# A change to a kernel

A Trainium2 kernel in Tile. Each change is traced through the code before it is run; then its result is given, and at the end why.

## The inputs

From the reference program:

~~~python
D_MODEL = 1024
BATCH = 1
SEQ = 512
DEPTH = 2
GRID_W = 64
CTX_LEN = 256
EPS = 1e-6
N_MOD = 9
D_FF = 2816
D_CONV = 512
CONV_W = 3
MLA_HEADS = 8
MLA_NOPE = 64
MLA_ROPE = 32
MLA_V = 64
MLA_Q_RANK = 256
MLA_KV_RANK = 128
MLA_SCALE = (MLA_NOPE + MLA_ROPE) ** -0.5
ROPE_BASE = 10000.0
Q_BLOCK = 128
EVEN_Q_START = 3 * D_CONV
EVEN_KV_START = EVEN_Q_START + MLA_Q_RANK
D_EVEN_IN = EVEN_KV_START + MLA_KV_RANK + MLA_ROPE
D_EVEN_OUT = D_CONV + MLA_HEADS * MLA_V
HGRN_HEADS = 8
HGRN_EXPAND = 128
D_HGRN = HGRN_HEADS * HGRN_EXPAND
HGRN_SCALE = HGRN_EXPAND ** -0.5
HGRN_CHUNK = 64
D_ODD_IN = 5 * D_HGRN
N_EVEN = (DEPTH + 1) // 2
N_ODD = DEPTH // 2
kernel_name = "hybrid_conv_mla_hgrn2_macaron_dit"
_drawn_inputs = setup_inputs
def setup_inputs(seed: int = 0) -> dict:
    key = jax.random.key(seed)
    ks = jax.random.split(key, 22)
    def nrm(k, shape, scale=1.0):
        return jax.random.normal(k, shape, jnp.float32) * scale
    def w(k, shape, fan_in, scale=1.0):
        return nrm(k, shape, scale * fan_in ** -0.5)
    def gain(k, shape):
        return 1.0 + nrm(k, shape, 0.02)
    return {
        "x": nrm(ks[0], (BATCH, SEQ, D_MODEL)),
        "c": nrm(ks[1], (BATCH, D_MODEL)),
        "ctx": nrm(ks[2], (BATCH, CTX_LEN, D_MODEL)),
        "c_ctx": nrm(ks[3], (D_MODEL,)),
        "ada_w": w(ks[4], (DEPTH, D_MODEL, N_MOD * D_MODEL), D_MODEL, 0.5),
        "ada_b": nrm(ks[5], (DEPTH, N_MOD * D_MODEL), 0.02),
        "norm_g": gain(ks[6], (DEPTH, 3, D_MODEL)),
        "ffn_w1": w(ks[7], (DEPTH, 2, D_MODEL, D_FF), D_MODEL),
        "ffn_w3": w(ks[8], (DEPTH, 2, D_MODEL, D_FF), D_MODEL),
        "ffn_w2": w(ks[9], (DEPTH, 2, D_FF, D_MODEL), D_FF),
        "even_w_in": w(ks[10], (N_EVEN, D_MODEL, D_EVEN_IN), D_MODEL),
        "even_conv_w": w(ks[11], (N_EVEN, CONV_W, D_CONV), CONV_W),
        "mla_q_norm_g": gain(ks[12], (N_EVEN, MLA_Q_RANK)),
        "mla_w_uq": w(ks[13], (N_EVEN, MLA_Q_RANK, MLA_HEADS * (MLA_NOPE + MLA_ROPE)), MLA_Q_RANK),
        "mla_kv_norm_g": gain(ks[14], (N_EVEN, MLA_KV_RANK)),
        "mla_w_ukv": w(ks[15], (N_EVEN, MLA_KV_RANK, MLA_HEADS * (MLA_NOPE + MLA_V)), MLA_KV_RANK),
        "even_w_out": w(ks[16], (N_EVEN, D_EVEN_OUT, D_MODEL), D_EVEN_OUT),
        "odd_w_in": w(ks[17], (N_ODD, D_MODEL, D_ODD_IN), D_MODEL),
        "hgrn_lb_logits": nrm(ks[18], (DEPTH, 2, D_HGRN), 0.1),
        "hgrn_g_norm_g": gain(ks[19], (N_ODD, HGRN_EXPAND)),
        "odd_w_out": w(ks[20], (N_ODD, D_HGRN, D_MODEL), D_HGRN),
        "final_norm_g": gain(ks[21], (D_MODEL,)),
    }
def setup_inputs(seed=0):
    import zlib
    import numpy as np
    out = dict(_drawn_inputs(seed))
    spreads = {}
    factors = {'ctx': 4.694,
     'norm_g': 3.933,
     'mla_q_norm_g': 23.147,
     'mla_kv_norm_g': 24.458,
     'hgrn_lb_logits': 3.88,
     'hgrn_g_norm_g': 54.945,
     'final_norm_g': 7.603}
    for name, (base, spread) in spreads.items():
        noise = np.random.default_rng([zlib.crc32(name.encode()), seed]).standard_normal(out[name].shape)
        drawn = base * np.exp(spread * noise) if base else spread * noise
        out[name] = __import__('jax').numpy.asarray(drawn.astype(out[name].dtype))
    for name, factor in factors.items():
        out[name] = (out[name] * factor).astype(out[name].dtype)
    return out
~~~

## The kernel

This version passes the check below. Parts that the changes do not touch are left out, as marked.

~~~python
from contextlib import ExitStack
import numpy as np
import concourse.bass as bass
import concourse.tile as tile
from concourse import mybir
F32 = mybir.dt.float32
F32R = mybir.dt.float32r
I32 = mybir.dt.int32
AF = mybir.ActivationFunctionType
ALU = mybir.AluOpType
AX = mybir.AxisListType
P = 128
D = 1024
KD = 8
SEQ = 512
CTX = 256
TOK = SEQ + CTX
DFF = 2816
NF = DFF // P
EPS = 1e-6
NMOD = 9
HEADS = 8
MLA_SCALE = (64 + 32) ** -0.5
HG_SCALE = 128 ** -0.5
CH2 = [(0, 384), (384, 384)]
CHX = [(0, 512)]
CHX2 = [(0, 256), (256, 256)]
# ... lines 28 to 31 left out
PK_LB = PK_FG + 8
# ... lines 33 to 37 left out
def segs(c0, w):
    out = []
    if c0 < SEQ:
        e = min(c0 + w, SEQ)
        out.append((0, c0, e - c0, 0))
    if c0 + w > SEQ:
# ... lines 44 to 59 stand in the diff
        self.n += 1
        return f"{s}_{self.n}"
    def psum(self, to, **bufs):
        self.psm = {
            tag: to.enter_context(self.tc.tile_pool(
                name=self.name(f"ps{tag}"), bufs=n, reuse_waits="tile", space=bass.MemoryType.PSUM))
            for tag, n in bufs.items()
        }
    def mm_ps(self, tag="mm"):
        return self.psm[tag].tile([P, 512], F32, tag=tag, name=self.name(tag))
    def aux_ps(self):
        return self.psa.tile([P, 512], F32, tag="aux", name=self.name("aux"))
    def unit(self, src, w=1024):
        nc = self.nc
        raw = self.rawp.tile([P, 1024], F32, tag="raw", name=self.name("raw"))
        nc.sync.dma_start(out=raw[:, :w], in_=src)
        hl = self.whl.tile([P, 2, 1024], F32R, tag="whl", name=self.name("whl"))
        self.split(hl[:, 0, :w], hl[:, 1, :w], raw[:, :w])
        return hl
# ... lines 79 to 89 stand in the diff
        self.pk = c.tile([P, PK_N], F32, name="pk")
        nc.sync.dma_start(out=self.pk, in_=t["pk"])
        self.ident = c.tile([P, P], F32, name="ident")
        nc.sync.dma_start(out=self.ident, in_=t["ident"])
        self.xs = [c.tile([P, KD, SEQ], F32, name="xx"), c.tile([P, KD, CTX], F32, name="xc")]
# ... lines 95 to 109 left out
        self.mT = [c.tile([P, 2, 72], F32, name=f"mT{l}") for l in range(2)]
        self.sp = [[c.tile([P, 2, KD], F32, name=f"sp{l}{j}") for j in range(3)] for l in range(2)]
        self.gh = [[c.tile([P, 2, KD], F32, name=f"gh{l}{j}") for j in range(2)] for l in range(2)]
    def load_x(self):
        nc, t = self.nc, self.t
        c = CH2[0][1]
        for k in range(0, KD, 4):
            nc.sync.dma_start(out=self.xs[0][:, k:k + 4, :c], in_=t["xT"][:, k:k + 4, 0:c])
    def load_rest(self):
        nc, t = self.nc, self.t
        c = CH2[0][1]
        nc.sync.dma_start(out=self.xs[0][:, :, c:], in_=t["xT"][:, :, c:SEQ])
        nc.sync.dma_start(out=self.xs[1], in_=t["xT"][:, :, SEQ:TOK])
    def ada_round(self, l, r, ps=None):
        nc, t = self.nc, self.t
        ncol = 2048 if r < 4 else 1024
        w = ncol // 4
        nq = w // P
        ps = self.aux_ps() if ps is None else ps
        for k in range(KD):
            for c0 in range(0, ncol, 1024):
                raw = self.adap.tile([P, 1024], F32, tag="ada", name=self.name("ada"))
                nc.sync.dma_start(
                    out=raw, in_=t["ada_w"][l, k * P:(k + 1) * P, 2048 * r + c0:2048 * r + c0 + 1024])
                for i in range(1024 // w):
                    g = c0 // w + i
                    nc.tensor.matmul(
# ... lines 137 to 143 stand in the diff
            nc.tensor.transpose(pt[:, q * P:(q + 1) * P], sb[:, q * P:(q + 1) * P], self.ident)
        b0 = 16 * r
        ptv = pt[:, :w].rearrange("p (q g c) -> p c g q", q=nq, g=4)
        bias = self.pk[:, PK_ADAB + 72 * l + b0:PK_ADAB + 72 * l + b0 + 4 * nq]
        for cond in range(2):
            nc.vector.tensor_tensor(
                out=self.mT[l][:, cond, b0:b0 + 4 * nq].rearrange("p (g q) -> p g q", g=4),
                in0=ptv[:, cond],
                in1=bias.rearrange("p (g q) -> p g q", g=4),
                op=ALU.add,
            )
    def ada_sp(self, l, j):
        g = self.pk[:, PK_NG + (3 * l + j) * 8:PK_NG + (3 * l + j) * 8 + 8]
        for cond in range(2):
            self.nc.vector.scalar_tensor_tensor(
                out=self.sp[l][j][:, cond, :], in0=self.mT[l][:, cond, (3 * j + 1) * 8:(3 * j + 2) * 8],
                scalar=1.0, in1=g, op0=ALU.add, op1=ALU.mult,
            )
    def ada_gh(self, l, j):
        m = 2 if j == 0 else 8
        self.nc.vector.tensor_scalar(
            out=self.gh[l][j], in0=self.mT[l][:, :, m * 8:(m + 1) * 8], scalar1=0.5, scalar2=None,
            op0=ALU.mult,
        )
    def rstd_bcast(self, acc, w, d):
        nc = self.nc
        nt = w // P
# ... lines 171 to 176 left out
        nc.vector.tensor_scalar(
            out=ms[:, :nt], in0=ss[:, :nt], scalar1=EPS, scalar2=None, op0=ALU.add
        )
        rs = self.small.tile([P, 4], F32, tag="rs", name=self.name("rs"))
# ... lines 181 to 187 stand in the diff
            )
        R = self.aux_ps()
        nc.tensor.matmul(
            R[:, :w], self.ones, dg[:, :nt, :].rearrange("p a b -> p (a b)"), start=True, stop=True
        )
# ... lines 193 to 201 stand in the diff
                )
            if k:
# ... lines 204 to 213 stand in the diff
                    scalar=self.sp[l][j][:, cond, k:k + 1], in1=R[:, off:off + n],
# ... lines 215 to 242 stand in the diff
        n = len(units)
        for c0, w in chunks:
            for d in range(KD):
                ps = self.mm_ps()
                for i, hl in enumerate(units):
                    bH, bL = rhs(i, c0, w)
                    self.mm3(
                        ps[:, :w], hl[:, 0, d * P:(d + 1) * P], hl[:, 1, d * P:(d + 1) * P],
                        bH, bL, i == 0, i == n - 1,
                    )
                for cond, o, m, off in segs(c0, w):
                    xv = self.xs[cond][:, d, o:o + m]
                    nc.vector.scalar_tensor_tensor(
                        out=xv, in0=ps[:, off:off + m], scalar=gate(cond, d), in1=xv,
                        op0=ALU.mult, op1=ALU.add,
# ... lines 258 to 309 stand in the diff
        gate = lambda cond, d: self.mT[0][:, cond, 40 + d:41 + d]
        with ExitStack() as st:
# ... lines 312 to 321 stand in the diff
            self.psum(psA, mm=6)
            with ExitStack() as inner:
                self.whl = pool("whl", 3, inner)
                work = pool("work", 2, inner)
                rope = work.tile([P, SEQ], F32, name="rope", bufs=1)
                nc.sync.dma_start(out=rope[64:128, :], in_=t["rope"])
                raws = [work.tile([P, TOK], F32, tag="latraw", name=f"latraw{i}", bufs=3) for i in range(3)]
                units = [self.unit(t["ein"][12 + i]) for i in range(3)]
                for c0, w in chunks:
                    for i, hl in enumerate(units):
                        ps = self.mm_ps()
                        self.proj(ps[:, :w], hl, u, c0, w)
                        nc.scalar.activation(out=raws[i][:, c0:c0 + w], in_=ps[:, :w], func=AF.Copy)
# ... lines 335 to 349 stand in the diff
                            )
                            self.split(cH[:, i, c0:c0 + w], cL[:, i, c0:c0 + w], tt[:, :w])
                hl = self.unit(t["ein"][15])
                krf = work.tile([P, TOK], F32, tag="qf", name="krf")
# ... lines 354 to 361 left out
                for i in range(4):
# ... lines 363 to 368 left out
                    gc = work.tile([P, TOK], F32, tag="qf", name=self.name("gc"))
# ... lines 370 to 381 left out
                    cv = work.tile([P, TOK], F32, tag="qf", name=self.name("cv"))
# ... lines 383 to 401 left out
                    pending = lambda _, c0, w, a=a: (a[:, 0, c0:c0 + w], a[:, 1, c0:c0 + w])
                self.down([self.unit(t["eout"][3])], pending, chunks, gate)
            (cqH, cqL, ckH, ckL) = lat
            work = pool("work", 2, st)
            inner = st.enter_context(ExitStack())
# ... lines 407 to 425 stand in the diff
                for c0, w in chunks:
                    ps = self.mm_ps()
                    for kt in range(2):
                        s = slice(256 * kt + hc, 256 * kt + hc + P)
# ... lines 430 to 449 left out
            def attend(hp, rng, qk, bT):
# ... lines 451 to 453 left out
                for qT, kT in qk:
                    pt_ = taken("PT", PTs)
                    PT.append(pt_)
                    for i in range(2):
                        q0 = rng * 256 + i * P
                        S = pss.tile([P, 2, 512], F32, tag="S", name=self.name("S"))
# ... lines 460 to 480 left out
                        for k0 in range(0, nk, 3):
# ... lines 482 to 486 left out
                            nc.scalar.activation(
                                out=pt_[:, k0:k0 + n, i * P:(i + 1) * P],
                                in_=pt[:, :n * P].rearrange("p (k q) -> p k q", k=n), func=AF.Copy)
                o = self.mm_ps("o")
                for k, kt in enumerate(kts):
# ... lines 492 to 498 stand in the diff
            hu = self.unit(t["uqk"][0], 768)
            nxt = [project(e, hu) for e in range(2)]
            psA.close()
            psB = st.enter_context(ExitStack())
            self.psum(psB, o=1, mm=1)
            pss = psB.enter_context(tc.tile_pool(
                name="pss", bufs=2, reuse_waits="tile", space=bass.MemoryType.PSUM))
# ... lines 506 to 525 left out
            self.whl = pool("whl", 4, st)
            units = [self.unit(t["eout"][4 + i]) for i in (2, 3, 0, 1)]
            order = [downs[i] for i in (2, 3, 0, 1)]
            self.down(units[:2], lambda i, c0, w: order[i](0, c0, w), chunks[:1], gate, after)
# ... lines 530 to 536 stand in the diff
            self.whl = pool("whl", 3)
            self.psum(st, mm=3, ds=2, o=1)
            one = pool("one", 1)
            work = pool("work", 1)
            lb = one.tile([P, 3, 16], F32, name="lb")
            lo, hi = (self.pk[:, PK_LB + 16 * l:PK_LB + 16 * l + 16] for l in range(2))
# ... lines 543 to 560 left out
            rst = one.tile([P, SEQ], F32, name="rst")
            nc.vector.memset(rst, 1.0)
            nc.vector.memset(rst.rearrange("p (n c) -> p n c", c=64)[:, :, 0:1], 0.0)
            one1 = self.ones[:, 0:1].to_broadcast([P, CTX])
# ... lines 565 to 581 stand in the diff
                for dr in range(2):
                    hl = self.unit(t["oin"][1 + dr, h])
                    for c0, w in CH2:
# ... lines 585 to 589 left out
                hl = self.unit(t["oin"][0, h])
# ... lines 591 to 594 left out
            def project_g(h, z):
                hl = self.unit(t["oin"][3, h])
                ps = self.mm_ps()
# ... lines 598 to 604 stand in the diff
            def gates(h, q, z):
                nc.scalar.activation(out=z[:, :2 * TOK], in_=z[:, :2 * TOK], func=AF.Sigmoid)
# ... lines 607 to 613 stand in the diff
                    nc.scalar.activation(
                        out=b[:, dr, :], in_=zv[:, dr, :], func=AF.Ln, scale=lb[:, 1, col], bias=lb[:, 0, col])
# ... lines 616 to 618 left out
                    for c0, n, r in ((0, SEQ, rst), (SEQ, CTX, one1)):
                        bv = b[:, dr, c0:c0 + n]
                        if dr == 1:
                            bv = bv[:, ::-1]
# ... lines 623 to 638 stand in the diff
                    nc.vector.tensor_tensor(
                        out=ke[:, 0:SEQ].rearrange("p (n c) -> p n c", c=64),
                        in0=kt.rearrange("p (n c) -> p n c", c=64),
# ... lines 642 to 644 left out
            def direction(dr, parts, v, o):
# ... lines 646 to 657 left out
                S = work.tile([P, P], F32, tag="S", name=self.name("S"), bufs=4)
# ... lines 659 to 677 left out
                for i, n in enumerate(order):
# ... lines 679 to 682 left out
                    if i < 7:
                        nS = work.tile([P, P], F32, tag="S", name=self.name("S"), bufs=4)
                        nc.vector.scalar_tensor_tensor(
# ... lines 686 to 694 stand in the diff
                ms = self.small.tile([P, 4], F32, tag="ms", name=self.name("ms"))
                nc.vector.tensor_scalar(
# ... lines 697 to 703 stand in the diff
                pt = self.aux_ps()
                for p in range(4):
                    sl = slice(p * P, (p + 1) * P)
# ... lines 707 to 713 stand in the diff
                return work.tile([P, 2 * TOK + SEQ], F32, tag="z", name=self.name("z"), bufs=2)
            zs, qs, vs, ready = {}, {}, {}, {}
# ... lines 716 to 725 left out
            for h in range(HEADS):
                v = vs[h // 2][:, :, (h % 2) * P:(h % 2 + 1) * P]
                o = self.mm_ps("o")
                for dr in range(2):
                    direction(dr, ready[h][dr], v, o)
                if h in late:
                    project_g(h, zs[h])
# ... lines 733 to 739 stand in the diff
                    vs[h // 2 + 1] = values(h // 2 + 1)
                if h + 2 < HEADS:
# ... lines 742 to 746 left out
    def final(self):
        nc, t = self.nc, self.t
        y = []
# ... lines 750 to 800 stand in the diff
def _cols(a):
    return a.reshape(-1, P).T
# ... lines 803 to 835 left out
    last = np.concatenate([np.zeros((D, 64), np.float32), kr, kr[:, partner]], 1)
# ... lines 837 to 873 left out
~~~

## The check

Each version is built for the chip and then run in the instruction-level simulator with its race detector on. The run must end, and the outputs must be finite and agree with the reference within bounds. A version can fail by a data race, a semaphore race, a deadlock, NaN or inf, wrong values, a read of memory that it has not written, or a refusal by the build. The simulator fills memory that was never written with NaN and refuses most reads of bytes that still belong to an earlier tile. Tile gives a tile its slot at its first write; tiles of one tag take their slots in the order in which the code first writes them, while other ready work may be reordered; a deadlock over slots is found when the kernel is built.

## Change 1, to the kernel above

~~~diff
--- before.py
+++ after.py
@@ -44,16 +44,23 @@
         s = max(c0, SEQ)
         out.append((1, s - SEQ, c0 + w - s, s - c0))
     return out
+class Input:
+    def __init__(self, b):
+        self.t = [[b.slot([P, 2, TOK], F32R, f"u{z}") for _ in range(4)] for z in "HL"]
+    def hi(self, k, c0, w):
+        return self.t[0][k // 2][:, k % 2, c0:c0 + w]
+    def lo(self, k, c0, w):
+        return self.t[1][k // 2][:, k % 2, c0:c0 + w]
 class Builder:
     def __init__(self, tc, t, stack):
         self.tc, self.nc, self.t = tc, tc.nc, t
         nc = self.nc
         pool = lambda name, bufs, **k: stack.enter_context(tc.tile_pool(name=name, bufs=bufs, **k))
         self.const = pool("const", 1)
-        self.upool = pool("u", 2)
+        self.upool = pool("u", 14)
         self.rawp = pool("raw", 3)
         self.small = pool("small", 3)
-        self.tmp = pool("tmp", 2)
+        self.tmp = pool("tmp", 7)
         self.psa = pool("psa", 2, space=bass.MemoryType.PSUM)
         self.n = 0
     def name(self, s):
@@ -79,11 +86,11 @@
     def split(self, hi, lo, src):
         self.nc.scalar.activation(out=hi, in_=src, func=AF.Copy)
         self.nc.vector.tensor_tensor(out=lo, in0=src, in1=hi.bitcast(F32), op=ALU.subtract)
-    def mm3(self, out, aH, aL, bH, bL, start, stop):
-        nc = self.nc
-        nc.tensor.matmul(out, aH, bH, start=start, stop=False)
-        nc.tensor.matmul(out, aH, bL, start=False, stop=False)
-        nc.tensor.matmul(out, aL, bH, start=False, stop=stop)
+    def mm3(self, out, aH, aL, bH, bL, start, stop, more=False):
+        nc = self.nc
+        nc.tensor.matmul(out, aH, bH, start=start, stop=False, skip_group_check=more)
+        nc.tensor.matmul(out, aH, bL, start=False, stop=False, skip_group_check=more)
+        nc.tensor.matmul(out, aL, bH, start=False, stop=stop, skip_group_check=more)
     def setup(self):
         nc, t = self.nc, self.t
         c = self.const
@@ -137,7 +144,8 @@
                         ps[32 * g:32 * g + 32, :w], self.sc[:, k, :], raw[:, i * w:(i + 1) * w],
                         start=(k == 0), stop=(k == KD - 1),
                     )
-        sb = self.tmp.tile([P, 512], F32, tag="acc", name=self.name("adasb"))
+                yield
+        sb = self.tmp.tile([P, 512], F32, tag="t", name=self.name("adasb"))
         nc.vector.tensor_copy(sb[:, :w], ps[:, :w])
         pt = self.aux_ps() if l + r else self.mm_ps()
         for q in range(nq):
@@ -181,7 +189,7 @@
         nc.gpsimd.tensor_tensor(
             out=rs[:, :nt], in0=ms[:, :nt], in1=self.neghalf[:, :nt], op=ALU.pow
         )
-        dg = self.tmp.tile([P, 4, P], F32, tag="diag", name=self.name("diag"))
+        dg = self.tmp.tile([P, 4, P], F32, tag="diag", name=self.name("diag"), bufs=1)
         for i in range(nt):
             nc.vector.tensor_scalar(
                 out=dg[:, i, :], in0=self.ident, scalar1=rs[:, i:i + 1], scalar2=None, op0=ALU.mult
@@ -193,9 +201,9 @@
         return R
     def norm_stats(self, c0, w):
         nc = self.nc
-        acc = self.tmp.tile([P, 512], F32, tag="acc", name=self.name("acc"))
+        acc = self.tmp.tile([P, 512], F32, tag="t", name=self.name("acc"))
         for k in range(KD):
-            dst = acc if k == 0 else self.tmp.tile([P, 512], F32, tag="sq", name=self.name("sq"))
+            dst = acc if k == 0 else self.tmp.tile([P, 512], F32, tag="t", name=self.name("sq"))
             for cond, o, n, off in segs(c0, w):
                 nc.scalar.activation(
                     out=dst[:, off:off + n], in_=self.xs[cond][:, k, o:o + n], func=AF.Square
@@ -204,10 +212,10 @@
                 eng = nc.vector if k == KD - 1 else nc.gpsimd
                 eng.tensor_tensor(out=acc[:, :w], in0=acc[:, :w], in1=dst[:, :w], op=ALU.add)
         return self.rstd_bcast(acc, w, D)
-    def norm_apply(self, l, j, c0, w, R, uH, uL):
+    def norm_apply(self, l, j, c0, w, R, u):
         nc = self.nc
         for k in range(KD):
-            tt = self.tmp.tile([P, 512], F32, tag="nt", name=self.name("nt"))
+            tt = self.tmp.tile([P, 512], F32, tag="t", name=self.name("nt"))
             for cond, o, n, off in segs(c0, w):
                 nc.vector.scalar_tensor_tensor(
                     out=tt[:, off:off + n], in0=self.xs[cond][:, k, o:o + n],
@@ -215,28 +223,27 @@
                     op0=ALU.mult, op1=ALU.mult,
                 )
                 shift = self.mT[l][:, cond, 3 * j * 8 + k:3 * j * 8 + k + 1]
-                h = uH[:, k, c0 + off:c0 + off + n]
+                h = u.hi(k, c0 + off, n)
                 nc.scalar.activation(out=h, in_=tt[:, off:off + n], func=AF.Identity, bias=shift)
                 nc.vector.scalar_tensor_tensor(
-                    out=uL[:, k, c0 + off:c0 + off + n], in0=tt[:, off:off + n], scalar=shift,
+                    out=u.lo(k, c0 + off, n), in0=tt[:, off:off + n], scalar=shift,
                     in1=h.bitcast(F32), op0=ALU.add, op1=ALU.subtract,
                 )
-    def new_u(self):
-        return [self.upool.tile([P, KD, TOK], F32R, tag="u", name=self.name(f"u{z}")) for z in "HL"]
+    def slot(self, shape, dtype, name):
+        return self.upool.tile(shape, dtype, tag="u", name=self.name(name))
     def norm(self, l, j):
         u = []
         def after(c0, w):
             R = self.norm_stats(c0, w)
             if not u:
-                u.extend(self.new_u())
-            self.norm_apply(l, j, c0, w, R, *u)
+                u.append(Input(self))
+            self.norm_apply(l, j, c0, w, R, u[0])
         return u, after
     def proj(self, out, hl, u, c0, w):
-        uH, uL = u
         for k in range(KD):
             self.mm3(
                 out, hl[:, 0, k * P:(k + 1) * P], hl[:, 1, k * P:(k + 1) * P],
-                uH[:, k, c0:c0 + w], uL[:, k, c0:c0 + w], k == 0, k == KD - 1,
+                u.hi(k, c0, w), u.lo(k, c0, w), k == 0, k == KD - 1,
             )
     def down(self, units, rhs, chunks, gate, after=None):
         nc = self.nc
@@ -258,52 +265,219 @@
                     )
             if after is not None:
                 after(c0, w)
-    def ffn(self, l, s, u, after, chunks=CH2, fill=(), ends=None, before=None):
+    def t_(self, w):
+        return self.tmp.tile([P, 512], F32, tag="t", name=self.name("t"))[:, :w]
+    def halves(self, l, j, chs):
+        T = {}
+        def after(c0, w, R=None):
+            R = self.norm_stats(c0, w) if R is None else R
+            if not T:
+                T["f"] = [self.slot([P, 4, w], F32, "Tf") for _ in range(4)]
+                for n in ("11", "21", "1", "2", "22"):
+                    T[n] = [self.slot([P, 4, w], F32R, f"T{n}{z}") for z in "HL"]
+            (self.halves_first if c0 == 0 else self.halves_second)(l, j, c0, w, R, T)
+        return T, after
+    def modulated(self, l, j, k, c0, w, R, out):
+        nc = self.nc
+        tt = self.t_(w)
+        for cond, o, n, off in segs(c0, w):
+            nc.vector.scalar_tensor_tensor(
+                out=tt[:, off:off + n], in0=self.xs[cond][:, k, o:o + n],
+                scalar=self.sp[l][j][:, cond, k:k + 1], in1=R[:, off:off + n], op0=ALU.mult, op1=ALU.mult,
+            )
+            nc.scalar.activation(
+                out=out[:, off:off + n], in_=tt[:, off:off + n], func=AF.Identity,
+                bias=self.mT[l][:, cond, 3 * j * 8 + k:3 * j * 8 + k + 1])
+    def halves_first(self, l, j, c0, w, R, T):
+        for k in range(KD):
+            n, kk = ("11", k) if k < 4 else ("21", k - 4)
+            f = T["f"][k // 4][:, kk, :]
+            self.modulated(l, j, k, c0, w, R, f)
+            self.split(T[n][0][:, kk, :], T[n][1][:, kk, :], f)
+    def halves_second(self, l, j, c0, w, R, T):
+        nc = self.nc
+        b11, b21, b12, b22 = [[t[:, k, :] for k in range(4)] for t in T.pop("f")]
+        sub = lambda out, a, b: nc.gpsimd.tensor_tensor(out=out, in0=a, in1=b, op=ALU.subtract)
+        put = lambda n, k, f: self.split(T[n][0][:, k, :], T[n][1][:, k, :], f)
+        f = []
+        for k in range(4):
+            self.modulated(l, j, k, c0, w, R, b12[k])
+            f.append(self.t_(w))
+            sub(f[k], b12[k], b11[k])
+            put("1", k, f[k])
+        for k in range(4):
+            self.modulated(l, j, k + 4, c0, w, R, b22[k])
+            sub(f[k], b22[k], f[k])
+            put("2", k, f[k])
+            sub(f[k], b21[k], f[k])
+        T["3"] = [self.slot([P, 4, w], F32R, f"T3{z}") for z in "HL"]
+        for k in range(4):
+            f3 = self.t_(w)
+            sub(f3, b22[k], b12[k])
+            put("3", k, f3)
+            put("22", k, b22[k])
+        T["4"] = [self.slot([P, 4, w], F32R, f"T4{z}") for z in "HL"]
+        for k in range(4):
+            put("4", k, f[k])
+    def pair(self, src, f0):
+        out = []
+        for f in (f0, f0 + 1):
+            raw = self.rawp.tile([P, 1024], F32, tag="raw", name=self.name("raw"))
+            self.nc.sync.dma_start(out=raw, in_=src[f])
+            out.append(raw)
+        return out
+    def block(self, src):
+        hl = self.whl.tile([P, 2, 512], F32R, tag="whl", name=self.name("whl"))
+        self.split(hl[:, 0, :], hl[:, 1, :], src)
+        return hl
+    def seven(self, raws, T, w):
+        nc = self.nc
+        (a11, a12), (a21, a22) = [(r[:, :512], r[:, 512:]) for r in raws]
+        made = {}
+        def S(n, a, b, op):
+            if n not in made:
+                made[n] = self.sums.tile([P, 512], F32, tag="S", name=self.name("S"))
+                nc.gpsimd.tensor_tensor(out=made[n], in0=a, in1=b, op=op)
+            return made[n]
+        def left(n):
+            if n == 1:
+                return S(1, a21, a22, ALU.add)
+            if n == 2:
+                return S(2, S(1, a21, a22, ALU.add), a11, ALU.subtract)
+            if n == 3:
+                return S(3, a11, a21, ALU.subtract)
+            return S(4, a12, S(2, None, None, None), ALU.subtract)
+        src = {
+            "11": lambda: a11, "1": lambda: left(1), "2": lambda: left(2), "3": lambda: left(3),
+            "21": lambda: a12, "22": lambda: left(4), "4": lambda: a22,
+        }
+        def product(n, ps, start=True):
+            hl = self.block(src[n]())
+            tH, tL = T[n]
+            for k in range(4):
+                sl = slice(k * P, (k + 1) * P)
+                self.mm3(
+                    ps[:, :w], hl[:, 0, sl], hl[:, 1, sl], tH[:, k, :], tL[:, k, :], start and k == 0, k == 3,
+                    not start)
+        return product
+    def up(self, product, w, put, head):
+        nc = self.nc
+        add = lambda out, a, b: nc.vector.tensor_tensor(out=out, in0=a, in1=b, op=ALU.add)
+        c = self.mm_ps()
+        product("1", c)
+        b = self.mm_ps()
+        product("2", b)
+        U = self.t_(w)
+        add(U, head, b[:, :w])
+        d = self.mm_ps()
+        product("3", d)
+        V = self.t_(w)
+        add(V, U, c[:, :w])
+        product("22", c, False)
+        add(V, V, d[:, :w])
+        put(1, 1, V)
+        V = self.t_(w)
+        add(V, U, c[:, :w])
+        put(0, 1, V)
+        product("4", d, False)
+        add(U, U, d[:, :w])
+        put(1, 0, U)
+    def up_head(self, product, w, put):
+        a = self.mm_ps()
+        product("11", a)
+        keep = self.t_(w)
+        self.nc.scalar.activation(out=keep, in_=a[:, :w], func=AF.Copy)
+        product("21", a, False)
+        put(0, 0, a[:, :w])
+        return keep
+    def down2(self, items, c, chs, gate, after=None, step=None):
+        nc = self.nc
+        c0, w = chs[c]
+        for d in range(KD):
+            ps = self.mm_ps()
+            sl = slice((d % 4) * P, (d % 4) * P + P)
+            for i, (hl, g) in enumerate(items):
+                hl = hl[d // 4]
+                self.mm3(
+                    ps[:, :w], hl[:, 0, sl], hl[:, 1, sl], g[c][:, 0, :], g[c][:, 1, :], i == 0, i == len(items) - 1)
+            for cond, o, m, off in segs(c0, w):
+                xv = self.xs[cond][:, d, o:o + m]
+                nc.vector.scalar_tensor_tensor(
+                    out=xv, in0=ps[:, off:off + m], scalar=gate(cond, d), in1=xv, op0=ALU.mult, op1=ALU.add)
+            if step and d % 3 == 2:
+                step()
+        if after is not None:
+            after(c0, w)
+    def ffn(self, l, s, T, after, chs=CH2, fill=()):
         nc, t = self.nc, self.t
         fill = list(fill)
         gate = lambda cond, d: self.gh[l][s][:, cond, d:d + 1]
-        pending = None
-        G = 2
+        w = chs[0][1]
+        NG = NF // 2
+        def steps(todo):
+            for f in todo:
+                yield from f() or ()
+        todo = steps(fill)
+        per = 0
+        step = lambda: next(todo, None)
         with ExitStack() as st:
             self.psum(st, mm=6)
-            self.whl = st.enter_context(self.tc.tile_pool(name=self.name("whl"), bufs=7, reuse_waits="tile"))
-            gp = st.enter_context(self.tc.tile_pool(name=self.name("g"), bufs=4, reuse_waits="tile"))
+            pool = lambda name, bufs: st.enter_context(
+                self.tc.tile_pool(name=self.name(name), bufs=bufs, reuse_waits="tile"))
+            self.whl = pool("whl", 10 if not fill else 9)
+            gp = pool("g", 6)
+            self.sums = pool("sums", 3 if not fill else 2)
             if fill:
-                self.adap = st.enter_context(
-                    self.tc.tile_pool(name=self.name("ada"), bufs=5, reuse_waits="tile"))
-            ahead = {}
-            if before is not None:
-                ahead = {w: self.unit(t[w][l, s, 0]) for w in ("w1", "w3")}
-                before()
-            for f0 in range(0, NF, G):
-                last = f0 + G == NF
-                chs = (ends or chunks) if f0 == 0 else chunks
-                w1, w3 = [
-                    [ahead.pop(w) if w in ahead else self.unit(t[w][l, s, f]) for f in range(f0, f0 + G)]
-                    for w in ("w1", "w3")
-                ]
-                g = [
-                    gp.tile([P, 2, TOK], F32R, tag="g", name=self.name("g")) for _ in range(G)
-                ]
-                for c0, w in chs:
-                    for i in range(G):
-                        p1, p3 = self.mm_ps(), self.mm_ps()
-                        self.proj(p1[:, :w], w1[i], u, c0, w)
-                        sl = self.tmp.tile([P, 512], F32, tag="sq", name=self.name("sl"))
-                        nc.scalar.activation(out=sl[:, :w], in_=p1[:, :w], func=AF.Silu)
-                        self.proj(p3[:, :w], w3[i], u, c0, w)
-                        nc.vector.tensor_tensor(out=sl[:, :w], in0=sl[:, :w], in1=p3[:, :w], op=ALU.mult)
-                        self.split(g[i][:, 0, c0:c0 + w], g[i][:, 1, c0:c0 + w], sl[:, :w])
-                if pending is not None and not last:
-                    self.down(*pending, chunks, gate)
-                w2 = [self.unit(t["w2"][l, s, f]) for f in range(f0, f0 + G)]
-                rhs = lambda i, c0, w, g=g: (g[i][:, 0, c0:c0 + w], g[i][:, 1, c0:c0 + w])
+                self.adap = pool("ada", 2)
+            pending = None
+            def w2(n):
+                out = []
+                for r in self.pair(t["w2"][l, s], 2 * n):
+                    out.append([self.block(r[:, :512]), self.block(r[:, 512:])])
+                return out
+            for n in range(NG):
+                last = n == NG - 1
+                g = [[None, None] for _ in range(2)]
+                sl = {}
+                def first(i, c, x):
+                    y = x if x.space != bass.MemoryType.PSUM else self.t_(w)
+                    nc.scalar.activation(out=y, in_=x, func=AF.Silu)
+                    sl[i, c] = y
+                def second(i, c, x):
+                    y = sl[i, c]
+                    nc.vector.tensor_tensor(out=y, in0=y, in1=x, op=ALU.mult)
+                    self.split(g[i][c][:, 0, :], g[i][c][:, 1, :], y)
+                def room():
+                    for c in range(2):
+                        for i in range(2):
+                            g[i][c] = gp.tile([P, 2, w], F32R, tag="g", name=self.name("g"))
+                p1 = self.seven(self.pair(t["w1"][l, s], 2 * n), T, w)
+                if n == 0:
+                    room()
+                    h1 = self.up_head(p1, w, first)
+                    p3 = self.seven(self.pair(t["w3"][l, s], 0), T, w)
+                    h3 = self.up_head(p3, w, second)
+                    self.up(p1, w, first, h1)
+                    self.up(p3, w, second, h3)
+                else:
+                    self.up(p1, w, first, self.up_head(p1, w, first))
+                    items = [(hl, gg) for hl, gg in zip(w2(n - 1), pending)]
+                    self.down2(items, 0, chs, gate, step=step)
+                    if not last:
+                        self.down2(items, 1, chs, gate, step=step)
+                    room()
+                    p3 = self.seven(self.pair(t["w3"][l, s], 2 * n), T, w)
+                    self.up(p3, w, second, self.up_head(p3, w, second))
+                for _ in range(3):
+                    step()
                 if last:
-                    both = lambda i, c0, w, a=pending[1], b=rhs: a(i, c0, w) if i < G else b(i - G, c0, w)
-                    self.down(pending[0] + w2, both, ends or chunks, gate, after)
-                pending = (w2, rhs)
-                if fill:
-                    fill.pop(0)()
+                    now = [(hl, gg) for hl, gg in zip(w2(n), g)]
+                    self.down2(now, 0, chs, gate, after)
+                    items = [(hl, gg) for hl, gg in zip(w2(n - 1), pending)]
+                    self.down2(now + items, 1, chs, gate, after)
+                pending = g
+            for _ in todo:
+                pass
     def even_mixer(self, u, after):
         nc, t, tc = self.nc, self.t, self.tc
         chunks = CH2
@@ -312,10 +486,11 @@
             def pool(name, bufs, to):
                 return to.enter_context(tc.tile_pool(name=self.name(name), bufs=bufs, reuse_waits="tile"))
             one = pool("one", 1, st)
-            kTs = [one.tile([P, 2, TOK], F32R, name=f"kT{i}") for i in range(4)]
-            lat = [one.tile([P, n, TOK], F32R, name=f"lat{i}") for i, n in enumerate((2, 2, 1, 1))]
+            kTs = [self.slot([P, 2, TOK], F32R, "kT") for _ in range(4)]
+            lat = [self.slot([P, 2, TOK], F32R, "lat") for _ in range(2)]
+            lat += [one.tile([P, 1, TOK], F32R, name=f"lat{i}") for i in range(2)]
             def rotate(f, rope):
-                a = self.tmp.tile([P, SEQ], F32, tag="acc", name=self.name("rop"))
+                a = self.tmp.tile([P, SEQ], F32, tag="t", name=self.name("rop"))
                 nc.vector.tensor_tensor(out=a[64:128, :], in0=f[64:128, 0:SEQ], in1=rope[64:128, :], op=ALU.mult)
                 nc.vector.tensor_tensor(out=f[64:96, 0:SEQ], in0=a[64:96, :], in1=a[96:128, :], op=ALU.add)
             psA = st.enter_context(ExitStack())
@@ -335,15 +510,15 @@
                 for which, gcol, d, raw in ((0, PK_QG, 256, raws[:2]), (2, PK_KVG, 128, raws[2:])):
                     cH, cL = lat[which], lat[which + 1]
                     for c0, w in chunks:
-                        acc = self.tmp.tile([P, 512], F32, tag="acc", name=self.name("acc"))
+                        acc = self.tmp.tile([P, 512], F32, tag="t", name=self.name("acc"))
                         for i, r in enumerate(raw):
-                            dst = acc if i == 0 else self.tmp.tile([P, 512], F32, tag="sq", name=self.name("sq"))
+                            dst = acc if i == 0 else self.tmp.tile([P, 512], F32, tag="t", name=self.name("sq"))
                             nc.scalar.activation(out=dst[:, :w], in_=r[:, c0:c0 + w], func=AF.Square)
                             if i:
                                 nc.vector.tensor_tensor(out=acc[:, :w], in0=acc[:, :w], in1=dst[:, :w], op=ALU.add)
                         R = self.rstd_bcast(acc, w, d)
                         for i, r in enumerate(raw):
-                            tt = self.tmp.tile([P, 512], F32, tag="nt", name=self.name("nt"))
+                            tt = self.tmp.tile([P, 512], F32, tag="t", name=self.name("nt"))
                             nc.vector.scalar_tensor_tensor(
                                 out=tt[:, :w], in0=r[:, c0:c0 + w], scalar=self.pk[:, gcol + i:gcol + i + 1],
                                 in1=R[:, :w], op0=ALU.mult, op1=ALU.mult,
@@ -407,19 +582,18 @@
             self.whl = pool("whl", 2, inner)
             qp = pool("qp", 3, inner)
             uv = self.unit(t["uv"], 512)
-            slot = self.upool.tile([P, 8, TOK], F32, tag="u", name="slotA")
-            V = slot[:, 0:4, :].rearrange("p a b -> p (a b)").rearrange("p (k c) -> p k c", k=6)
-            prs = [slot[:, 4 + i, :] for i in range(2)]
-            qfs = [slot[:, 6 + i, :] for i in range(2)]
-            slot = self.upool.tile([P, 24, 256], F32, tag="u", name="slotB")
-            PTs = [slot[:, 6 * i:6 * i + 6, :] for i in range(3)]
-            rope = slot[:, 18:20, :].rearrange("p a b -> p (a b)")
+            V = [self.slot([P, 3, 512], F32, "V") for _ in range(2)]
+            prs, qfs = [
+                [x[:, i, :] for i in range(2)] for x in (self.slot([P, 2, TOK], F32, n) for n in ("pr", "qf"))
+            ]
+            PTs = [self.slot([P, 6, 256], F32, "PT") for _ in range(3)]
+            rope = self.slot([P, 3, 512], F32, "rope")[:, 0, :]
             nc.sync.dma_start(out=rope[64:128, :], in_=t["rope"])
             for i in range(6):
                 ps = self.mm_ps()
                 sl = slice(i * P, (i + 1) * P)
                 self.mm3(ps, ckH[:, 0, sl], ckL[:, 0, sl], uv[:, 0, :512], uv[:, 1, :512], True, True)
-                nc.scalar.activation(out=V[:, i, :], in_=ps, func=AF.Copy)
+                nc.scalar.activation(out=V[i // 3][:, i % 3, :], in_=ps, func=AF.Copy)
             def project(h, hu):
                 hc = (h % 2) * P
                 qf = qfs[h % 2]
@@ -492,7 +666,7 @@
                     for e in range(2):
                         c = (2 * hp + e) * 64
                         nc.tensor.matmul(
-                            o[64 * e:64 * e + 64, :256], V[:, kt, c:c + 64], PT[e][:, k, :],
+                            o[64 * e:64 * e + 64, :256], V[kt // 3][:, kt % 3, c:c + 64], PT[e][:, k, :],
                             start=k == 0, stop=k == nk - 1)
                 q0 = rng * 256
                 self.split(bT[:, 0, q0:q0 + 256], bT[:, 1, q0:q0 + 256], o[:, :256])
@@ -530,7 +704,6 @@
             self.down(units, lambda i, c0, w: order[i](0, c0, w), chunks[1:], gate, after)
     def odd_mixer(self, u, after):
         nc, t, tc = self.nc, self.t, self.tc
-        uH, uL = u
         with ExitStack() as st:
             pool = lambda name, bufs: st.enter_context(
                 tc.tile_pool(name=self.name(name), bufs=bufs, reuse_waits="tile"))
@@ -565,17 +738,20 @@
             attm = [one.tile([P, 4, P], F32, name=f"attm{i}") for i in range(2)]
             for a in attm:
                 nc.vector.memset(a, 0.0)
+            vs_ = [self.slot([P, 6, 256], F32, "v") for _ in range(2)]
+            b_, ke_ = [self.slot([P, 2, TOK], F32, n) for n in ("b", "ke")]
+            ys_ = [self.slot([P, 2, SEQ], F32R, "y") for _ in range(2)]
             gate = lambda cond, d: self.mT[1][:, cond, 40 + d:41 + d]
             def values(hp):
-                v = work.tile([P, 6, 256], F32, tag="v", name=self.name("v"), bufs=2)
+                v = vs_[hp % 2]
                 hls = [self.unit(t["oi"][hp, i]) for i in range(2)]
                 for i in range(6):
                     ps = self.mm_ps()
-                    sl = slice(i * P, (i + 1) * P)
                     for k in range(KD):
                         hl, c = hls[k // 4], slice((k % 4) * 256, (k % 4) * 256 + 256)
                         self.mm3(
-                            ps[:, :256], uH[:, k, sl], uL[:, k, sl], hl[:, 0, c], hl[:, 1, c], k == 0, k == KD - 1)
+                            ps[:, :256], u.hi(k, i * P, P), u.lo(k, i * P, P), hl[:, 0, c], hl[:, 1, c], k == 0,
+                            k == KD - 1)
                     nc.scalar.activation(out=v[:, i, :], in_=ps[:, :256], func=AF.Copy)
                 return v
             def project(h, z):
@@ -598,7 +774,7 @@
                 self.proj(ps, hl, u, 0, SEQ)
                 nc.scalar.activation(out=z[:, 2 * TOK:], in_=ps, func=AF.Copy)
             def gate_g(z):
-                sg = self.tmp.tile([P, SEQ], F32, tag="nt", name=self.name("sg"))
+                sg = self.tmp.tile([P, SEQ], F32, tag="t", name=self.name("sg"))
                 nc.scalar.activation(out=sg, in_=z[:, 2 * TOK:], func=AF.Sigmoid)
                 nc.vector.tensor_tensor(out=z[:, 2 * TOK:], in0=z[:, 2 * TOK:], in1=sg, op=ALU.mult)
             late = (HEADS - 2, HEADS - 1)
@@ -607,7 +783,7 @@
                 if h not in late:
                     gate_g(z)
                 zv = z[:, :2 * TOK].rearrange("p (d t) -> p d t", d=2)
-                b = work.tile([P, 2, TOK], F32, tag="b", name=self.name("b"))
+                b = b_
                 out = []
                 for dr in range(2):
                     col = slice(dr * 8 + h, dr * 8 + h + 1)
@@ -623,16 +799,16 @@
                         nc.vector.tensor_tensor_scan(bv, r, bv, 0.0, ALU.mult, ALU.add)
                 for dr in range(2):
                     last = TOK - 1 if dr == 0 else SEQ
-                    qt = self.tmp.tile([P, SEQ], F32, tag="acc", name=self.name("qt"))
+                    qt = self.tmp.tile([P, SEQ], F32, tag="t", name=self.name("qt"))
                     nc.scalar.activation(out=qt, in_=b[:, dr, 0:SEQ], func=AF.Exp)
                     dec = work.tile([P, 8], F32, tag="dec", name=self.name("dec"), bufs=4)
                     ends = qt.rearrange("p (n c) -> p n c", c=64)[:, :, 63 if dr == 0 else 0]
                     nc.vector.tensor_copy(dec, ends)
                     nc.vector.tensor_tensor(out=qt, in0=qt, in1=q, op=ALU.mult)
-                    kt = self.tmp.tile([P, SEQ], F32, tag="sq", name=self.name("kt"))
+                    kt = self.tmp.tile([P, SEQ], F32, tag="t", name=self.name("kt"))
                     nc.scalar.activation(out=kt, in_=b[:, dr, 0:SEQ], func=AF.Exp, scale=-1.0)
                     nc.vector.tensor_tensor(out=kt, in0=kt, in1=zv[:, dr, 0:SEQ], op=ALU.mult)
-                    ke = work.tile([P, TOK], F32, tag="ke", name=self.name("ke"), bufs=2)
+                    ke = ke_[:, dr, :]
                     nc.scalar.activation(
                         out=ke[:, SEQ:], in_=b[:, dr, SEQ:], func=AF.Exp, scale=-1.0, bias=b[:, dr, last:last + 1])
                     nc.vector.tensor_tensor(out=ke[:, SEQ:], in0=ke[:, SEQ:], in1=zv[:, dr, SEQ:], op=ALU.mult)
@@ -686,9 +862,9 @@
                             out=nS, in0=S, scalar=dec[:, n:n + 1], in1=ds[n % 2][:, (n // 2) * P:(n // 2 + 1) * P],
                             op0=ALU.mult, op1=ALU.add)
                         S = nS
-            def readout(o, sg):
+            def readout(o, sg, y):
                 ss = self.small.tile([P, 4], F32, tag="ss", name=self.name("ss"))
-                og = self.tmp.tile([P, 512], F32, tag="nt", name=self.name("og"))
+                og = self.tmp.tile([P, 512], F32, tag="t", name=self.name("og"))
                 for p in range(4):
                     sl = slice(p * P, (p + 1) * P)
                     nc.scalar.activation(out=og[:, sl], in_=o[:, sl], func=AF.Square, accum_out=ss[:, p:p + 1])
@@ -697,7 +873,7 @@
                     out=ms, in0=ss, scalar1=1.0 / P, scalar2=EPS, op0=ALU.mult, op1=ALU.add)
                 rs = self.small.tile([P, 4], F32, tag="rs", name=self.name("rs"))
                 nc.gpsimd.tensor_tensor(out=rs, in0=ms, in1=self.neghalf[:, :4], op=ALU.pow)
-                on = self.tmp.tile([P, 512], F32, tag="nt", name=self.name("on"))
+                on = self.tmp.tile([P, 512], F32, tag="t", name=self.name("on"))
                 for p in range(4):
                     sl = slice(p * P, (p + 1) * P)
                     nc.scalar.activation(out=on[:, sl], in_=o[:, sl], func=AF.Copy, scale=rs[:, p:p + 1])
@@ -707,7 +883,6 @@
                     nc.tensor.transpose(pt[:, sl], on[:, sl], self.ident)
                 nc.vector.scalar_tensor_tensor(
                     out=sg, in0=pt, scalar=self.pk[:, PK_GN:PK_GN + 1], in1=sg, op0=ALU.mult, op1=ALU.mult)
-                y = work.tile([P, 2, SEQ], F32R, tag="y", name=self.name("y"), bufs=2)
                 self.split(y[:, 0, :], y[:, 1, :], sg)
                 return lambda _, c0, w: (y[:, 0, c0:c0 + w], y[:, 1, c0:c0 + w])
             def new_z():
@@ -733,7 +908,7 @@
                     gate_g(zs[h])
                 if h == HEADS - 1:
                     self.down(*downs.pop(0), CHX, gate)
-                rhs = readout(o, zs[h][:, 2 * TOK:])
+                rhs = readout(o, zs[h][:, 2 * TOK:], ys_[h % 2])
                 if h + 1 < HEADS:
                     ready[h + 1] = gates(h + 1, qs[h + 1], zs[h + 1])
                 if h % 2 == 0 and h + 2 < HEADS:
@@ -750,51 +925,52 @@
         def after(c0, w):
             R = self.norm_stats(c0, w)
             if not y:
-                y.append(self.upool.tile([P, KD, TOK], F32, tag="u", name="y"))
+                y.extend(self.slot([P, 2, TOK], F32, "y") for _ in range(4))
             for k in range(KD):
                 nc.vector.scalar_tensor_tensor(
-                    out=y[0][:, k, c0:c0 + w], in0=self.xs[0][:, k, c0:c0 + w],
+                    out=y[k // 2][:, k % 2, c0:c0 + w], in0=self.xs[0][:, k, c0:c0 + w],
                     scalar=self.pk[:, PK_FG + k:PK_FG + k + 1], in1=R[:, :w], op0=ALU.mult, op1=ALU.mult)
-                if k % 4 == 3:
-                    nc.sync.dma_start(out=t["out"][:, k - 3:k + 1, c0:c0 + w], in_=y[0][:, k - 3:k + 1, c0:c0 + w])
+                if k % 2:
+                    nc.sync.dma_start(out=t["out"][:, k - 1:k + 1, c0:c0 + w], in_=y[k // 2][:, :, c0:c0 + w])
         return after
     def run(self):
-        nc = self.nc
         self.setup()
         self.load_x()
-        u = self.new_u()
-        def before():
+        T, apply = self.halves(0, 0, CH2)
+        with ExitStack() as st:
+            self.psum(st, mm=2)
+            self.adap = st.enter_context(self.tc.tile_pool(name="ada0", bufs=8, reuse_waits="tile"))
             R = self.norm_stats(*CH2[0])
-            self.ada_round(0, 0, self.mm_ps())
+            for _ in self.ada_round(0, 0, self.mm_ps()):
+                pass
             self.load_rest()
             self.ada_sp(0, 0)
-            self.norm_apply(0, 0, *CH2[0], R, *u)
-            self.norm_apply(0, 0, *CH2[1], self.norm_stats(*CH2[1]), *u)
+            apply(*CH2[0], R)
+            apply(*CH2[1])
         def r(l, i):
             return lambda: self.ada_round(l, i)
-        def derive():
-            self.ada_gh(0, 1)
-            for j in range(3):
-                self.ada_sp(1, j)
-            for j in range(2):
-                self.ada_gh(1, j)
-            for j in (1, 2):
-                self.ada_sp(0, j)
         def first():
-            self.ada_round(0, 1)
+            yield from self.ada_round(0, 1)
             self.ada_gh(0, 0)
-        fill = [first] + [r(0, i) for i in (2, 3, 4)] + [r(1, i) for i in range(5)] + [derive]
+        def derive(l):
+            def f():
+                self.ada_gh(l, 1)
+                for j in range(1 - l, 3):
+                    self.ada_sp(l, j)
+                if l:
+                    self.ada_gh(1, 0)
+            return f
         nxt, after = self.norm(0, 1)
-        self.ffn(0, 0, u, after, fill=fill, before=before)
-        u, (nxt, after) = nxt, self.norm(0, 2)
-        self.even_mixer(u, after)
-        u, (nxt, after) = nxt, self.norm(1, 0)
-        self.ffn(0, 1, u, after)
+        self.ffn(0, 0, T, after, fill=[first] + [r(0, i) for i in (2, 3, 4)] + [derive(0)])
+        u, (nxt, after) = nxt, self.halves(0, 2, CH2)
+        self.even_mixer(u[0], after)
+        u, (nxt, after) = nxt, self.halves(1, 0, CH2)
+        self.ffn(0, 1, u, after, fill=[r(1, i) for i in range(5)] + [derive(1)])
         u, (nxt, after) = nxt, self.norm(1, 1)
         self.ffn(1, 0, u, after)
-        u, (nxt, after) = nxt, self.norm(1, 2)
-        self.odd_mixer(u, after)
-        self.ffn(1, 1, nxt, self.final(), CHX, ends=CHX2)
+        u, (nxt, after) = nxt, self.halves(1, 2, CHX2)
+        self.odd_mixer(u[0], after)
+        self.ffn(1, 1, nxt, self.final(), CHX2)
 def body(tc, t):
     with ExitStack() as stack:
         Builder(tc, t, stack).run()
~~~

### Trace

1. Hunks in order.
- `Input`: 8 tag-`u` tiles `[P,2,TOK]` F32R.
- Pools: `upool` 2→14, `tmp` 2→7; tags acc/sq/nt merge into `t`; `diag` bufs=1.
- `mm3` gains `skip_group_check`.
- `ada_round` becomes a generator, yielding per `raw`.
- `norm_apply`, `norm`, `proj` go through `Input`.
- New `halves*`, `seven`, `up`, `up_head`, `down2`: a seven-product scheme. `ffn` is rewritten with pools whl 9/10, g 6, sums 2/3, ada 2, PSUM mm 6.
- `even_mixer`, `odd_mixer`, `final`: buffers move to `u` slots.
- `run`: new prologue, new fill lists, `halves` feeding each `ffn`.

2. Algebra. S1=a21+a22, S2=S1−a11, S3=a11−a21, S4=a12−S2. T1=b12−b11, T2=b22−T1, T4=b21−T2, T3=b22−b12. c11=P1+a12·b21. U=P1+S2T2. c22=U+S1T1+S3T3. c12=U+S1T1+S4·b22. c21=U+S3T3+a22·T4. This is the Winograd form with T4's sign absorbed, and the `put` indices match (row i, chunk c). The continued groups (`start=False`) each own a whole bank, so their written-bits are still set.

3. Do `sp` and `gh` get written before use? With fill, each `down2(step=step)` steps at d=2 and d=5, and each n adds 3 steps. Rounds yield 16,16,16,8.
- `first` writes `gh[0][0]` through `ada_gh(0,0)` only after the 16 yields of round 1, so on step 17.
- Steps: n=0 gives 3. At n=1, `down2(items,0,...)` at d=0 reads `gate(cond,0)=self.gh[0][0][...]` after only 3 steps.
- n=1 brings the count to 10. n=2 reaches 14 in its `down2` calls and 17 at its end.
- So the `down2` calls of n=1 and n=2 are traced before `ada_gh(0,0)`. The old code ran `first` whole at the end of f0=0, ahead of the first `down`.
- `gh` is a const tile that nothing else writes in the printed lines. The read comes first in program order, so Tile orders the later write after it. This read of unwritten SBUF is certain if the build passes.

4. `derive(0)`. Total steps are 3 + 9×7 + 5 = 71. Needed: 17 for `first`; round 2 ends on step 33, round 3 on 49, round 4 on 57, where `derive(0)` also runs, writing `sp[0][1]`, `sp[0][2]`, `gh[0][1]`. That precedes `after` at n=10. For ffn(0,1): 72 yields, and `derive(1)` runs on step 73. `after` = `halves(1,0)` is called in the last `down2` after 71 steps and reads `sp[1][0]`, written only in `for _ in todo`. That is a second unwritten read, met later.

5. Do the `u` slots (14) suffice in the prologue? Chunk 0 writes f0, f1, 11H/L, 21H/L: 6. The second half writes f2, 1H/L: 9; then f3, 2H/L: 12. `T["3"]` H/L makes 14. Then `put("22",0,...)` needs slots 15 and 16.
- f0 (b11) is last read by `sub(f[k], b12[k], b11[k])` in the first loop, and f1 (b21) by `sub(f[k], b21[k], f[k])` in the second. Both are freed, so 22H/L fit.
- f2 and f3 are freed after the third loop, and `T["4"]` takes their slots.
- The final count is exactly 14 live.

6. End of ffn(0,0). `after(chunk 0)` creates `Input` (8 slots). All products of n=10 were traced earlier and do not depend on it, so T frees. The next line `w2(n - 1)` needs only whl.

7. Pool g (6), last trip: pending holds 4. Chunk 0 of pending is consumed, freeing 2, so 2 live plus 4 new make 6. That fits.

8. whl (9). `w2` makes 4 blocks. At the last n, `items` are read only in chunk 0 and then reloaded. `now` 4 + reloaded 4 = 8 ≤ 9. At n=0 blocks are transient.

9. rawp (3) and sums (2) at n=0. p1's pair takes 2 raws, live until `product("4")` of p1 reads a22. `p3 = self.seven(self.pair(w3...))` needs 2 more: slot 3, and a fourth that waits for a p1 raw to be released.
- `up_head(p3)` uses a11 and a12, both in p3's first raw, so it proceeds.
- The second DMA is not needed until `up(p3)`, after `up(p1)`. Fill DMAs follow later, so this causes no cycle.
- sums=2 in `up`: S1, then S2 (reads S1). S3 needs a slot. S1 is read by its block split and by S2 only, so it frees. S4 needs S2 live plus a slot; S3 frees after its split. Two slots suffice.

10. Tag `t` (7) at n=0. keep h1, y(0,0), keep h3: y(0,0) frees after `second(0,0)`. `up(p1)`: h3, h1→U, V, V', so at most 5. `up(p3)`: sl(1,1), sl(0,1), sl(1,0), h3, U; h3 frees, V makes 5. For n≥1: 4 sl live across `down2`, plus `adasb` transient, then keep 5. `put(0,0)` frees one, giving 4; U 5, V 5 or 6. It fits. `halves_second`: 4 f plus tt or f3, also within 7.

11. PSUM. The generator holds one `aux` tile across many steps; `pt` takes the second. `rstd_bcast` in ffn(0,0) comes after round 4 ends. In ffn(0,1), `after` needs `aux` while round 4's `ps` is finished but unread (71 or 72 yields); one slot remains and R frees per chunk. Prologue: R holds one aux; `ps` and `pt` use mm=2.

12. even_mixer `u` slots. Input 8 + lat 2 + kT 4 = 14. After Input dies: 6 + V 2 + pr, qf 2 + PT 3 + rope 1 = 14. `after(chunk 0)` needs 6 once attention buffers are dead. odd_mixer: 8+2+2+2 = 14. There `after` is called through `down` in left-out lines; which chunks it gets there is not printed. With `halves(1,2,CHX2)`, ffn(1,1) uses w=256 and needs both halves, so a call with (0,512) alone would leave `T["3"]` missing and give `[P,4,512]` F32 tiles of 8 KiB; lines 742 to 746 decide this.

13. SBUF in ffn(0,0), KiB per partition: u 84, xs 24, raw 12, t 14, diag 2, whl 36, g 18, sums 4, ada 8 = 202. Constants add ident 0.5, ones 0.5, sc about 1, mT 1.1, pk and small tiles, roughly 4 to 5. The Trainium skill, SBUF page, gives about 208 KiB usable. In bytes: 206,848 printed against about 212,800, leaving about 6,000 for constants that are partly left out. The total cannot be closed. Without fill: whl 40, sums 6, no ada gives 200.

14. Operand legality. The GpSimd `sub` and `S` operands are all SBUF. `add(U, head, b)` has one PSUM input. `second(0,0,a)` has one PSUM input.

15. Weighing. No printed line gives a certain build refusal or slot cycle, though space and the odd-mixer `after` remain open. The read of `gh[0][0]` at n=1 of the first ffn precedes its only write on every schedule, with the `sp[1][0]` read behind it. As a scalar operand it may surface as NaN in `xs`, but the first event is a read of never-written memory. The version is expected to fail there.

Verdict before the run: it reads memory that it has not written, or goes out of bounds (chance of passing: 3 in 100).

### Result

The version read memory that it had not written, or went out of bounds.

~~~text
RuntimeError: Attempt to read data for sbuf tensor gh00_100 (id: 24) accessed memory that's uninitialized
~~~

## Trying a fix

Step 3 found it: gh00_100 in the message is `gh[0][0]`, read at n=1 after 3 steps, written on step 17. Step 4's late `sp[1][0]` is the same slip. A repair must spend 17 steps at n=0; that one count cures both.

~~~diff
--- before.py
+++ after.py
@@ -469,5 +469,5 @@
                     p3 = self.seven(self.pair(t["w3"][l, s], 2 * n), T, w)
                     self.up(p3, w, second, self.up_head(p3, w, second))
-                for _ in range(3):
+                for _ in range(3 if n else 17):
                     step()
                 if last:
~~~

Step 17 now runs `ada_gh(0, 0)` before n=1 reads a gate. In the second `ffn`, 17 + 8 × 7 = 73 steps run `derive(1)` by the end of n=8, before `after`. Pools and space stay the same, and `adasb` still needs one slot beside at most four held ones. The remaining risk is a slot cycle from the changed order, or wrong values that the early stop hid; both look less likely than a pass. Chance of passing: 80 in 100.

The patched version passed the check.

The pass confirms that `gh[0][0]` is now written before the first gate read; it agrees with the count for `sp[1][0]`, whose late read no run showed. The patched version was not run on a chip. The patch cures the fault.

"must spend 17 steps at n=0" is too strong: the missing steps could also stand in n=1 ahead of `down2`. It gives up spreading round 1 over later trips, and `ffn(0, 1)` takes 14 extra steps where two would do.

## Why change 1 failed

The rule comes from the code: a generator's instructions are traced only when `next` reaches them, and Tile takes its dependencies from traced order, so a write traced after its reader cannot supply it. The earlier kernel ran `fill.pop(0)()` whole at the end of f0=0, before any `down`.

By the code, a chip would multiply `ps` by stale SBUF bytes and add the product into `xs`, so it would be harmed too (not run).

The trace in hindsight. Step 3 decided it; its counts (3, 10, 14, 17) and step 4's (71 against 73) recount correctly. The failing run stopped before step 4's fault, so no run showed that one.

Step 11 is false in "round 4's `ps` is finished but unread (71 or 72 yields)": in the failing version the count is exactly 71, and round 4 holds yields 65 to 72, so its k=7 matmuls are not yet traced. In the patched version that round is complete by then.

Step 6 is false in "needs only whl": `w2(n - 1)` also takes two `raw` tiles through `self.pair`. Step 9 keeps both of p1's raws until `product("4")`, but the first is last read when S4 reads a12, in `product("22")`. Neither slip touches the verdict.

Step 12 rested on left-out lines for the odd-mixer `after`. Because the build went through, that `after` cannot get (0, 512) alone, as a plain `down` over `CHX` would give it. Step 13 estimated constants whose tiles are partly left out. The failing version built and reached the simulator, which settles the doubts on SBUF space, slot cycles and a missing `T["3"]`.

To carry over. When work that writes a tile becomes a generator advanced in steps, count the advances traced before the first reader of each value it produces. Code after the last of n yields runs on advance n+1.
